# A change to a kernel

A Trainium2 kernel in raw Bass. Each change is traced through the code before it is run; then its result is given, and at the end why.

## The inputs

From the reference program:

~~~python
D_MODEL = 2048
BATCH = 1
SEQ = 256
DEPTH = 2
CHUNK = 64
Q_BLOCK = 128
N_A = DEPTH // 2
N_B = DEPTH - N_A
RWKV_HEAD = 64
RWKV_HEADS = D_MODEL // RWKV_HEAD
DECAY_LORA = max(32, int(round(1.8 * D_MODEL ** 0.5 / 32)) * 32)
AAA_LORA = max(32, int(round(1.8 * D_MODEL ** 0.5 / 32)) * 32)
GN_EPS = 64e-5
DIFF_HEADS = D_MODEL // 256
DIFF_HEAD_DIM = D_MODEL // DIFF_HEADS // 2
SUBLN_EPS = 1e-5
DEEPNORM_ALPHA = (2.0 * DEPTH) ** 0.25
DEEPNORM_BETA = (8.0 * DEPTH) ** -0.25
LN_EPS = 1e-5
DEPTH_2 = 1
N_META = 16
POOL_WIDTH = D_MODEL // 2
POOL_WINDOWS = (2, 4, 8, 16)
N_POOL_GROUPS = len(POOL_WINDOWS)
POOL_GROUP_DIM = POOL_WIDTH // N_POOL_GROUPS
CONV_WIDTH = D_MODEL // 2
CONV_KERNEL = 31
D_FF = 4 * D_MODEL
IN_COLS = POOL_WIDTH + 2 * CONV_WIDTH + 2 * D_MODEL
RMS_EPS = 1e-6
_drawn_inputs = setup_inputs
def setup_inputs(seed=0):
    out = dict(first_inputs(seed))
    for name, value in second_inputs(seed + 1).items():
        if name != "x":
            out[name + "_2"] = value
    return out
def setup_inputs(seed=0):
    import zlib
    import numpy as np
    out = dict(_drawn_inputs(seed))
    spreads = {}
    factors = {'a_mu_lora': 5.28,
     'a_w1': 8.0,
     'a_w2': 8.0,
     'a_k_k': 7.893,
     'a_k_a': 5.662,
     'a_gn_g': 5.921,
     'a_gn_b': 22.965,
     'b_lambda': 8.0,
     'b_subln_g': 7.82,
     'ln_b': 3.906,
     'b_dw_2': 3.358,
     'conv_ln_b_2': 6.52}
    for name, (base, spread) in spreads.items():
        noise = np.random.default_rng([zlib.crc32(name.encode()), seed]).standard_normal(out[name].shape)
        drawn = base * np.exp(spread * noise) if base else spread * noise
        out[name] = __import__('jax').numpy.asarray(drawn.astype(out[name].dtype))
    for name, factor in factors.items():
        out[name] = (out[name] * factor).astype(out[name].dtype)
    return out
~~~

## The kernel

This version passes the check below. Parts that the changes do not touch are left out, as marked.

~~~python
from contextlib import ExitStack
import numpy as np
import concourse.bass as bass
from concourse import mybir
F32 = mybir.dt.float32
F32R = mybir.dt.float32r
ALU = mybir.AluOpType
ACT = mybir.ActivationFunctionType
AX = mybir.AxisListType
P = 128
T = 256
C = 2048
KT = C // P
HEADS, N = 32, 64
CH = 64
# ... lines 16 to 19 left out
RING = 4
SLABS = 8
GW = 512
DECAY = float(np.exp(-0.5))
# ... lines 24 to 27 left out
LAM_INIT = 0.8 - 0.6 * float(np.exp(-0.3))
TAPS = 31
FIRST_HEAD, PER = 9, 6
WINDOWS = (2, 4, 8, 16)
CONST = {}
def constants():
# ... lines 34 to 40 stand in the diff
        parts[f"level{lv}"] = ((s // (2 * m) == t // (2 * m)) & ((s // m) % 2 == 1) & ((t // m) % 2 == 0)) * 1.0
    parts["blocks"] = (s // 16 == np.arange(4)[None, :]) * 1.0
    parts["restart"] = np.tile((np.arange(T)[None, :] % CH != 0) * 1.0, (P, 1))
    parts["ones"] = np.ones((P, P))
    at = 0
    for name, a in parts.items():
        CONST[name] = (at, a.shape[1])
        at += a.shape[1]
    return np.ascontiguousarray(np.concatenate(list(parts.values()), 1).astype(np.float32))
CONSTANTS = constants()
def distances():
    q, k = np.arange(2)[None, :, None] * P + np.arange(P)[:, None, None], np.arange(T)[None, None, :]
    return np.where(k // CH <= q // CH, -np.abs(q - k) * 1.0, -1e30).astype(np.float32)
# ... lines 54 to 68 left out
    def do(self, ins, sig=None):
        sig = sig or self.own
        ins.then_inc(sig.sem, 1)
        sig.n += 1
        self.past.append((sig.sem, sig.n))
    def prev(self, back=1):
        self.eng.wait_ge(*self.past[-back])
def program(nc, ins, out):
    ctx = ExitStack()
    with ctx:
# ... lines 79 to 87 left out
        M = sb("M", [P, KT, N])
        gn_row = sb("gn_row", [P, GW])
        gC = sb("gC", [P, KT, T // CH])
        small = sb("small", [P, 256])
# ... lines 92 to 97 left out
        R = sb("regions", [P, 7, 4096])
        ps = ctx.enter_context(nc.psum_tensor("ps", [P, 8, 512], F32))
        ab_dram = nc.dram_tensor("ab_scratch", [CH, 2, 4, HEADS // 2, N], F32)
        gate_dram = nc.dram_tensor("gate_scratch", [P, KT, T], F32)
        def cs(name):
            return cst[:, CONST[name][0]:CONST[name][0] + CONST[name][1]]
        def ve(name, j=None):
            a, n = VEC[name]
            return vec[:, a:a + n] if j is None else vec[:, a + j:a + j + 1]
        def bank(b, n=1):
            return ps[:, b, :] if n == 1 else ps[:, b:b + n, :].rearrange("p b n -> p (b n)")
        raw_loaded = [sem(f"raw_loaded{q}") for q in range(RING)]
# ... lines 110 to 116 stand in the diff
            sqq_ready sq_free accq_ready tile_mm d_ready sq1_ready
            xh_ready n_hi q4_ready th_ready acc_act
            acc_dve extra_loaded meta_loaded grp_loaded lam_ready lam_exp lam_done sc_mm
            sc_read sc_ready e_ready at_ready att_mm attT_ready o_mm ostd_ready on_ready ot_mm ot_ready zb_ready
# ... lines 121 to 123 left out
        S = {n: sem(n) for n in names}
# ... lines 125 to 165 left out
        rk = [by_two(vtmp[1 + i], 2) for i in range(2)]
        tmpA = [R[:, 6, 1024 * i:1024 * (i + 1)] for i in range(4)]
        w1s = R[:, 6, 0:2 * KT * LORA].rearrange("p (a k n) -> p a k n", a=2, k=KT)
        w2s = R[:, 1, :].rearrange("p (a n) -> p a n", a=2)
        xx, xa = KR[:, :, 0, :], (KR[:, :, 1, :], R[:, 4, :].rearrange("p (k t) -> p k t", k=KT))
        hw = [R[:, 6, 3072 + i * T:3072 + (i + 1) * T] for i in range(2)]
        MIXES = ("mu_k", "mu_r", "mu_v", "mu_g")
# ... lines 173 to 179 stand in the diff
        fold_acc, fold_tmp, cmean, accQ, accS = (r6(256, 512), r6(768, 512), r6(1280, T), r6(1536, T),
                                                        r6(1792, T))
        sq1 = [r6(2048 + T * i, T) for i in range(4)]
        sqq, r2 = (r6(3072, 1024), M[:].rearrange("p k n -> p (k n)")), r6(0, T)
        dsum, lnrow = r6(0, T), r6(128, P)
        dg = r6(768, 512).rearrange("p (b a t) -> p b a t", b=2, a=2)
        mean2, msq2, var2, std2, rstd2, nb2 = (small[:, 240 + 2 * i:242 + 2 * i] for i in range(6))
        q4, q4sq = small[:, 252:254], small[:, 254:256]
        lnc = lambda n: lnv[:, 16 * n:16 * n + 16]
        LN_G, LN_B, POST, GG, BG, GP = (0, 1), (2, 3), 4, 5, 6, 7
        EARLY = 8
        four_t = lambda t_: t_.rearrange("p (k t) -> p k t", t=T)
# ... lines 192 to 197 stand in the diff
        AB, Tm, Yl = [R[:, 1, 3072 * i:3072 * i + 1024] for i in range(2)], R[:, 1, 2048:3072], R[:, 1, 1024:2048]
        blocks = lambda t_: t_.rearrange("p (b s t) -> p b s t", b=4, s=16)
        diag, inv, terms = blocks(Tm), blocks(Yl), R[:, 1, 0:1024]
        packed_ab = Tm.rearrange("p (c q t) -> p c q t", c=4, q=HEADS // 2)
# ... lines 202 to 210 left out
        side = lambda p: slice(N * p, N * p + N)
        gsums, gvars, gstd = small[:, 144:160], small[:, 160:176], small[:, 176:192]
# ... lines 213 to 228 left out
        a5 = lambda at, n: R[:, 5, at:at + n]
# ... lines 230 to 237 left out
        sm = lambda at, n: small[:, 64 + at:64 + at + n]
# ... lines 239 to 272 left out
        def split_hi(act, G, q):
            act.wait_ge(raw_loaded[q % RING], 16 * (2 * G + 1 + q // RING))
            if not (isinstance(G, int) and G == 0 and q < RING):
                act.wait_ge(slab_used, SLABS * G + q - RING + 1)
            nc.scalar.activation(whi[:, q % RING], wraw[:, q % RING], ACT.Copy).then_inc(hi_ready, 1)
        def split_lo(dve, G, q):
            dve.wait_ge(hi_ready, SLABS * G + q + 1)
            nc.vector.tensor_tensor(wlo[:, q % RING], wraw[:, q % RING], whi[:, q % RING].bitcast(F32),
                                    ALU.subtract).then_inc(lo_ready, 1)
        def group_slabs(eng, split, G, hook=None, slabs=SLABS, start=0):
            for u in range(start, slabs):
                g, q = (G, RING + u) if u < RING else (G + 1, u - RING)
                if not isinstance(g, int) or g < GROUPS:
                    split(eng, g, q)
                if hook:
                    hook(u)
        def store_out(eng, tb, c):
            cols = slice(c * GW, (c + 1) * GW)
# ... lines 291 to 293 left out
        def _(sp):
            def load_x(i, k0, k1):
                sp.dma_start(xT[:, k0:k1, :], xT_ap[:, k0:k1, 1:T + 1]).then_inc(S[f"x_loaded{i}"], 16)
            def load_group(G, w, col, first=False, w_rest=None, slabs=range(SLABS)):
                v = w.rearrange("(k p) n -> p k n", p=P)
                for q in slabs:
# ... lines 300 to 304 left out
                    if not (first and q < RING):
                        sp.wait_ge(lo_ready, SLABS * G + q - RING + 1)
# ... lines 307 to 341 left out
        def _(pool):
            def load_gain(n):
                for p in range(2):
                    pool.dma_start(gn_rows[n][side(p)].rearrange("t (i m) -> t i m", m=P),
                                   ins["a_gn_g"][0:1].rearrange("o (i a m) -> o a i m", a=2, m=P)[:, p, 4 * n:4 * n + 4]
                                   .broadcast_to([N, 4, P])).then_inc(S["gain_loaded"], 16)
            load_gain(0)
            pool.wait_ge(S["rk_bc"], 4)
# ... lines 350 to 352 left out
            def load_ab(c):
                for p in range(2):
                    pool.dma_start(AB[c % 2][side(p), :].rearrange("p (q n) -> p q n", n=N), ab_dram[:, p, c]).then_inc(S["ab_loaded"], 16)
# ... lines 356 to 377 left out
            pool.dma_start(lam, ins["b_lambda"][0:1].rearrange("o a n -> o (a n)").broadcast_to([P, 512]).rearrange("p (a n) -> p a n", a=4)).then_inc(S["extra_loaded"], 16)
# ... lines 379 to 381 left out
            pool.dma_start(rowsB[:, 0, :], ins["g_pre_mix_2"][0:1, :].broadcast_to([P, C])).then_inc(S["meta_loaded"], 16)
# ... lines 383 to 386 left out
            pool.dma_start(grow, ins["g_post_mlp_2"][0:1, :].broadcast_to([P, C])).then_inc(S["extra_loaded"], 16)
        @block.tensor
        def _(pe):
            mm = nc.tensor.matmul
# ... lines 391 to 396 left out
            def ws_group(G, outs, n, xh, xl, x_ready=None, hook=None, half_hook=None, slabs=SLABS):
                for q in range(slabs):
                    pe.wait_ge(lo_ready, SLABS * G + q + 1)
# ... lines 400 to 413 left out
            def wm_group(G, outs, xh, xl, first=True, last=True, x_ready=None, k0=0, hook=None, ready=S["xs_ready"]):
                for q in range(SLABS):
                    pe.wait_ge(lo_ready, SLABS * G + q + 1)
                    for kk in range(2):
# ... lines 418 to 420 left out
                        for tb in range(2):
                            c = slice(tb * P, (tb + 1) * P)
# ... lines 423 to 427 left out
            def wm_last(G, outs, xh, xl, k0):
                at = [(q, kk, tb) for q in range(RING) for kk in range(2) for tb in range(2)]
                at += [(q, kk, tb) for tb in range(2) for q in range(RING, SLABS) for kk in range(2)]
                for q, kk, tb in at:
                    if kk == tb == 0:
                        pe.wait_ge(lo_ready, SLABS * G + q + 1)
# ... lines 434 to 438 left out
            ones, one = cs("ones"), cs("ones")[:, 0:1]
            def keep_warm(n, b, lhs=cs("ones"), rhs=cs("ident")):
                for _ in range(n):
                    mm(ps[:, b, 0:P], lhs, rhs, start=True, stop=True)
            block = lambda t_, tb: t_[:, tb * P:(tb + 1) * P]
            def last_group(G, xh, xl, hook, after):
                outs = [ps[:, b, 0:T] for b in (2, 3, 6, 7)]
                ws_group(G, [(o, True) for o in outs], T, xh, xl, hook=hook, slabs=SLABS - 2)
                for b in range(4):
                    c = slice(b * P, (b + 1) * P)
                    for q in (SLABS - 2, SLABS - 1):
                        if b == 0:
                            pe.wait_ge(lo_ready, SLABS * G + q + 1)
# ... lines 452 to 457 left out
            def token_sums(i, centred):
                def after(b):
# ... lines 460 to 463 left out
                    if centred:
                        for tb in range(2):
                            mm(ps[:, 0, tb:tb + 1], block(dsum, tb), one, start=tb == 0, stop=False, skip_group_check=True)
                    for tb in range(2):
                        mm(ps[:, 5, 2 + tb:3 + tb], block(accQ, tb), one, start=tb == 0, stop=False, skip_group_check=True)
                    for tb in range(2):
                        mm(ps[:, 5, 2 + tb:3 + tb], block(sq1[2], tb), one, start=False, stop=False, skip_group_check=True)
                    if centred:
                        pe.wait_ge(S["d_ready"], 4 * i + 4)
                        for tb in range(2):
                            m_ = mm(ps[:, 0, tb:tb + 1], block(H[:, 15, :], tb), one, start=False, stop=True, skip_group_check=True)
                        m_.then_inc(S["stat_mm"], 1)
                    pe.wait_ge(S["sq1_ready"], 4 * i)
                    for tb in range(2):
                        m_ = mm(ps[:, 5, 2 + tb:3 + tb], block(sq1[3], tb), one, start=False, stop=True, skip_group_check=True)
                    m_.then_inc(S["stat_mm"], 1)
                return after
            def mean_of(i):
                def hook(q):
                    if q == 1:
                        pe.wait_ge(S["stat_dve"], BY_DVE[f"fold{i}"])
                        mm(ps[:, 4, 0:T], ones, accS, start=True, stop=True).then_inc(S["stat_mm"], 1)
                return hook
            def spread(i, terms):
                for a_, term in enumerate(terms):
                    pe.wait_ge(S["stat_dve"], BY_DVE[f"{term}{i}"])
                    for tb in range(2):
                        m_ = mm(block(ps[:, SPREAD[a_], :], tb), ones, dg[:, tb, a_, :], start=True, stop=True)
                    m_.then_inc(S["stat_mm"], 1)
            by_chunk = lambda name: lambda k: XS[name] + chunk_of[k] + 1
            def lora_z(h):
                if h < 4:
                    return
                for k in range(4 * (h - 4) // 3, 4 * (h - 3) // 3):
# ... lines 498 to 500 left out
                    for i in range(2):
                        m_ = mm(ps[0:LORA, 6 + i, 0:T], w1s[:, i, k, :], xa[i][:, k, :], start=k == 0, stop=k == KT - 1)
                        m_.then_inc(S["lora_z"], 1)
            def lora_zz(q):
                for n_ in (2 * q - 2, 2 * q - 1):
# ... lines 506 to 513 left out
                    for j in (2 * j2, 2 * j2 + 1):
                        m_ = mm(ps[:, 4 + n_ % 4, (j % 2) * T:(j % 2 + 1) * T], w2s[0:LORA, i, j * P:(j + 1) * P],
                                hw[i][0:LORA, :], start=True, stop=True)
                    m_.then_inc(S["lora_zz"], 1)
            pe.wait_ge(S["warm_ready"], 1)
            keep_warm(28, 7, warm, warm)
            for s in range(4):
                if s >= 2:
# ... lines 522 to 535 stand in the diff
                if s < 2:
                    pe.wait_ge(S["kraw_ready"], 3 + s)
                else:
                    pe.wait_ge(S["acc_free_dve"], s - 1)
                ws_group(G0["r"] + s, packed(2 * (s % 2)), T, ahi, alo, (lambda k: XS["r"] + k // 2 + 1) if s == 0 else None,
                         lambda q, s=s: ss(8 * s + q))
# ... lines 542 to 554 stand in the diff
                if g == 0:
# ... lines 556 to 563 stand in the diff
            for s in range(4):
                if s < 2:
                    pe.wait_ge(S["acc_free_dve"], 3 + s)
                else:
                    pe.wait_ge(S["acc_act"], s - 1)
                wm_group(G0["v"] + s, [bank(2 * (s % 2)), bank(2 * (s % 2) + 1)], ahi, alo,
                         x_ready=(lambda k: XS["v"] + k // 2 + 1) if s == 0 else None, hook=rk_hook(s) if s else bc)
            cols = lambda q: slice(q * N, (q + 1) * N)
            def within_tokens(f, o_bank, lhs, rhs, first=True, last=True):
                for i, p in SLOTS:
                    m_ = mm(ps[side(p), o_bank, cols(i)], lhs(f, i, p), rhs(f, i, p), start=first and i == 0, stop=last,
                            skip_group_check=True)
                return m_
            def into_tokens(fs, o_bank, lhs, rhs, first=True, last=True, sig=None):
                for i, p in SLOTS:
                    for f in fs:
                        m_ = mm(ps[side(p), o_bank + f, cols(i)], lhs(f, i, p), rhs(f, i, p), start=first and i == 0, stop=last,
# ... lines 581 to 583 left out
            def into_channels(o_bank, lhs, rhs, first=True, last=True, sig=None):
                for i, p in SLOTS:
                    for f in range(2):
                        m_ = mm(ps[side(f), o_bank + p, cols(i)], lhs(f, i, p), rhs(f, i, p), start=first and i == 0, stop=last,
# ... lines 588 to 590 left out
            flat = lambda t_: lambda f, i, p: t_[side(p), cols(8 * f + i)]
            key = lambda t_, c: lambda f, i, p: t_[side(f), i, c, p, :]
            chan = lambda t_, *at: lambda f, i, p: t_[(side(f), 2 * i + p) + at]
            def level(kind, c, f, lv):
                m_ = (c * 2 + lv - 4) * 2 + f
                ts = slice(c * CH, (c + 1) * CH)
                if kind == "ab":
                    if c > 1:
                        pe.wait_ge(S["ab_ready"], 2 * c - 3 + f)
                    else:
                        pe.wait_ge(S["rk_taken"], 1)
                        pe.wait_ge(S["bcm_ready"], 4)
                    into_tokens((f,), AB_BANK[c], key(Bc, c), chan(KR, 0, ts), sig=S["ab_mm"])
                if kind == "gather":
                    pe.wait_ge(S["ab_ready"], 6)
                    pe.wait_ge(S["ab_packed"], 4)
                    for t in range(16):
                        for p in range(2):
                            m_ = mm(ps[side(p), 6 + t // 8, cols(t % 8)], packed_ab[side(p)].rearrange("p c q t -> p (c q) t")[:, :, t],
                                    cs("ident64")[side(p), :], start=True, stop=True)
                    m_.then_inc(S["blocks_mm"], 1)
                if kind == "scatter":
                    pe.wait_ge(S["inv_ready"], 1)
                    pe.wait_ge(S["blocks_ready"], 1)
                    for t in range(16):
                        for p in range(2):
                            m_ = mm(ps[side(p), 6 + t // 8, cols(t % 8)], inv[side(p)].rearrange("p b s t -> p (b s) t")[:, :, t],
                                    cs("ident64")[side(p), :], start=True, stop=True)
# ... lines 619 to 647 left out
            for it in range(4):
                ts = slice(it * CH, (it + 1) * CH)
                am = lambda a_: lambda f, i, p: AM[side(p), 8 * f + i, a_, :]
                state = lambda f, i, p: M[side(f), 2 * i + p, :]
                value = lambda f, i, p: V[side(p), it, i, cols(f)]
                tok = lambda a_: lambda f, i, p: BKt[side(p), a_, i, cols(f)]
                def turn(t_, o_bank):
                    for i in range(KT // 2):
                        m_ = nc.tensor.transpose(ps[:, o_bank + i // 4, (i % 4) * P:(i % 4 + 1) * P], t_[:, i, it].rearrange("p a t -> p (a t)"), cs("ident"))
# ... lines 657 to 659 left out
                for n_ in range(2):
# ... lines 661 to 666 left out
                    for i, p in SLOTS[8 * n_:8 * n_ + 8]:
                        for f in range(2):
                            m_ = mm(ps[side(p), 2 + 2 * n_ + f, (i % 4) * P:(i % 4 + 1) * P].rearrange("p (a t) -> p a t", a=2),
                                    Kc[side(f), i, it, p, :], KR[side(f), 2 * i + p, :, ts], start=True, stop=True)
# ... lines 671 to 719 left out
            def lnv_turn(q):
                if q == 3:
                    pe.wait_ge(S["row_loaded"], 80)
                    nc.tensor.transpose(ps[:, 6, 0:80], lnrow[0:80, :], cs("ident")[0:80, 0:80]).then_inc(S["stat_mm"], 1)
# ... lines 724 to 789 left out
                            m_ = nc.tensor.transpose(ps[:, 6, n_ * P:(n_ + 1) * P], attn[:, n_ * P:(n_ + 1) * P], cs("ident"))
# ... lines 791 to 916 left out
                            m_ = nc.tensor.transpose(block(ps[:, 4 + 2 * (c % 2) + tb, :], k % 4), block(H[:, k, :], tb), cs("ident"))
                    m_.then_inc(S["stat_mm"], 1)
            for half in range(2):
# ... lines 920 to 932 left out
                def down_pair(i, s, parts):
# ... lines 934 to 936 left out
                        for part in parts:
# ... lines 938 to 947 left out
        def _(act):
            a = nc.scalar.activation
            st = Steps(act, S["act_step"])
            sig = {k: Signal(v) for k, v in S.items()}
            act.dma_start(vec[:, 0:HEAD_VEC], ins["vectors"][:, 0:HEAD_VEC]).then_inc(S["vec_loaded"], 16)
            def part(stage, u):
                if stage:
                    act.wait_ge(S["xs_ready"], SLABS * stage + max(u - 1, 0))
                for k in (2 * u, 2 * u + 1):
                    if stage == 0 and k in (0, 2, 4, 8):
                        act.wait_ge(S[f"x_loaded{(0, 2, 4, 8).index(k)}"], 16)
                    st.do(a(mixed(stage, k), xT[:, k, :], ACT.Copy, scale=rest(MIXES[stage], k)), sig["xp_ready"] if k % 2 else None)
            def mix_hi(stage, u):
                act.wait_ge(S["xm_ready"], SLABS * stage + u + 1)
                st.do(a(ahi[:, 2 * u:2 * u + 2, 0:T], mixed_pair(stage, u), ACT.Copy), sig["xa_hi"])
# ... lines 963 to 973 left out
            for u in range(RING):
                part(0, u + 1)
                split_hi(act, 0, u)
# ... lines 977 to 1001 left out
            for s in range(4):
                G = G0["k"] + s
                mix_r = next_mix(1, s)
                group_slabs(act, split_hi, G, (first_group, lora_loads, sigmoids, lambda u: (sigmoids(8 + u), mix_r(u)))[s]
                            if s != 2 else lambda u: (sigmoids(u), mix_r(u)))
                act.wait_ge(slab_used, SLABS * (G + 1))
                for i in range(2):
                    st.do(a(as_tiles(Kc[:, 2 * s + i]), in_tiles(four_t(bank(2 * (s % 2) + i))), ACT.Copy),
                          sig["kraw_ready"] if i else None)
                if s == 1:
                    act.wait_ge(S["lora_z"], 2 * KT)
                    st.do(a(hw[0][0:LORA, :], ps[0:LORA, 6, 0:T], ACT.Tanh), sig["lora_h"])
                    st.do(a(hw[1][0:LORA, :], ps[0:LORA, 7, 0:T], ACT.Copy), sig["lora_h"])
            act.wait_ge(S["dec_done"], 1)
            st.do(a(gC[:], KR[:, :, 1, CH - 1::CH], ACT.Exp, scale=-DECAY))
            def key_part(t):
# ... lines 1018 to 1020 left out
                j4 = slice(4 * g, 4 * g + 4)
                cum = KR[:, j4, 1, :]
                if w == 0:
                    if g:
                        act.wait_ge(S["kp_dve"], 2 * g - 1)
                    for i in range(2):
                        st.do(a(as_tiles(by_two(tmpA[2], 2)[:, i]), in_tiles(cum[:, 2 * i:2 * i + 2, :]), ACT.Exp, scale=DECAY),
# ... lines 1028 to 1030 left out
                if w == 2:
                    if g:
                        act.wait_ge(S["kp_dve"], 2 * g)
                    for b in range(4):
                        st.do(a(tile_of(by_two(tmpA[3], 2), b), tile_of(Bc, 4 * g + b), ACT.Identity, scale=ve("k_a", 4 * g + b),
                                bias=ka1[:, 4 * g + b:4 * g + b + 1]), sig["kp_act"] if b == 3 else None)
                if w == 3:
                    if g:
                        act.wait_ge(S["ss_done"], g)
                    for b in range(4):
                        st.do(a(chunks(tmpA[1][:, b * T:(b + 1) * T]), tile_of(Kc, 4 * g + b), ACT.Square, scale=ve("k_k", 4 * g + b)),
                              sig["sq_ready"] if b == 3 else None)
# ... lines 1043 to 1053 stand in the diff
                    key_part(8 * s + u)
# ... lines 1055 to 1070 stand in the diff
                for c in range(4):
                    for p in range(2):
                        st.do(a(V[side(p), c, 2 * s:2 * s + 2, :],
                                ps[side(c % 2), 2 * (s % 2) + c // 2, :].rearrange("t (i a m) -> t i a m", i=2, a=2)[:, :, p], ACT.Copy),
                              sig["acc_act"] if c == 3 and p else None)
            def bonus(c, h0, h1):
                if c == 0 and h0 == 0:
# ... lines 1078 to 1080 left out
                for h in range(h0, h1):
                    i, f = divmod(h, 2)
                    at = KT * c + h
                    st.do(a(bonus_of(c)[:, h * N:(h + 1) * N], V[:, c, i, f * N:(f + 1) * N], ACT.Identity, scale=rk_sums[:, at:at + 1],
                            bias=v_mean[:, at:at + 1]),
                          sig["bonus_ready"] if h == HEADS // 2 - 1 else None)
            def take_ab(c):
                if c == 0:
                    act.wait_ge(S["xs_ready"], XS["z"])
                for f in range(2):
                    act.wait_ge(S["ab_mm"], 2 * c + f + 1)
                    st.do(a(TTs[:, c, f * GW:(f + 1) * GW], bank(AB_BANK[c] + f), ACT.Copy, scale=-1.0), sig["ab_ready"])
            def store_ab(c):
                act.wait_ge(S["ab_ready"], 2 * c + 2)
                for p in range(2):
                    act.dma_start(ab_dram[:, p, c], TTs[side(p), c, :].rearrange("p (q n) -> p q n", n=N)).then_inc(S["ab_stored"], 16)
            def take_blocks():
                act.wait_ge(S["blocks_mm"], 1)
                st.do(a(diag.rearrange("p b s t -> p (b s) t"), bank(6, 2).rearrange("p (t s) -> p s t", t=16), ACT.Copy), sig["blocks_ready"])
            def place_blocks():
                act.wait_ge(S["blocks_mm"], 2)
                act.wait_ge(S["ab_stored"], 128)
                for b in range(4):
                    st.do(a(TTs.rearrange("p c (q n) -> p (c q) n", n=N)[:, :, 16 * b:16 * b + 16], bank(6, 2).rearrange("p (t h) -> p h t", t=16),
                            ACT.Copy, scale=cs("blocks")[:, b:b + 1]), sig["blocks_ready"])
# ... lines 1106 to 1117 left out
            for s in range(4):
                G = G0["g"] + s
                group_slabs(act, split_hi, G, g_hook(s))
                act.wait_ge(slab_used, SLABS * (G + 1))
# ... lines 1122 to 1128 left out
            def gn_sqrt(i, h0=0, h1=16):
# ... lines 1130 to 1132 left out
                st.do(a(gstd[:, h0:h1], gvars[:, h0:h1], ACT.Sqrt), sig["gn_std"])
            for it in range(4):
                for u in range(4 if it < 3 else 0):
# ... lines 1136 to 1138 left out
                    st.do(a(BKt[:, u // 2, 4 * (u % 2):4 * (u % 2) + 4, :], bank(u).rearrange("p (i m) -> p i m", i=4), ACT.Copy), sig["tok_ready"])
# ... lines 1140 to 1143 left out
                for f in range(2):
                    act.wait_ge(S["w_mm"], 2 * it + f + 1)
                    st.do(a(Wt[:, f * GW:(f + 1) * GW], bank(f), ACT.Copy), sig["w_sb"])
                if it:
                    gn_sqrt(it - 1)
                for f in range(2):
                    act.wait_ge(S["u_mm"], 2 * it + f + 1)
                    st.do(a(U[:, f * GW:(f + 1) * GW], bank(2 + f), ACT.Copy, scale=-1.0), sig["u_sb"])
                    if it == 3 and f == 0:
                        bonus(3, 10, 13)
                for f in range(2):
                    act.wait_ge(S["y_mm"], 2 * it + f + 1)
                    st.do(a(Yn[:, it, :].rearrange("p (i f n) -> p i f n", f=2, n=N)[:, :, f, :],
                            bank(4 + f).rearrange("p (i n) -> p i n", n=N), ACT.Copy), sig["y_sb"])
# ... lines 1158 to 1160 left out
            def z_hi(j2):
                act.wait_ge(S["z_f"], j2 + 1)
                st.do(a(ahi[:, 2 * j2:2 * j2 + 2, 0:T], zt[j2 % 4].rearrange("p (b t) -> p b t", b=2), ACT.Copy), sig["z_hi"])
            for j2 in range(7):
# ... lines 1165 to 1167 left out
                if 3 <= j2 < 6:
                    split_hi(act, G0["wout"], j2 + 1)
            z_hi(7)
            split_hi(act, G0["wout"], 7)
            def mean_hook(i):
                def hook(u):
                    if u == 0:
                        act.wait_ge(S["stat_mm"], MM[f"mean{i}"])
                        st.do(a(cmean, ps[:, 4, 0:T], ACT.Copy, scale=1.0 / (12 * P)), sig["stat_act"])
# ... lines 1177 to 1266 left out
            def evac_stage(name, n, evac, hook=None, start=0):
                for s in range(n):
                    G = G0[name] + s
                    group_slabs(act, split_hi, G, (lambda u, s=s: hook(8 * s + u)) if hook else None, start=start if s == 0 else 0)
                    act.wait_ge(slab_used, SLABS * (G + 1))
# ... lines 1272 to 1317 left out
            def four_hi(src_, k0, c, ready, n, done, G):
                act.wait_ge(ready, n)
                act.wait_ge(slab_used, SLABS * G + (k0 + 4 * c) // 2 + 2)
# ... lines 1321 to 1464 left out
            def residual(t):
# ... lines 1466 to 1469 left out
                if t in (42, 46, 50, 54):
                    c = (t - 42) // 4
                    act.wait_ge(S["stat_mm"], MM[f"turn{c}"])
                    st.do(a(Htok[:, :, c * GW:(c + 1) * GW], ps[:, 4 + 2 * (c % 2):6 + 2 * (c % 2), :], ACT.Copy), sig["th_ready"])
            for half in range(2):
                evac_stage(f"up{half}", 8, lambda s: up_evac(half, s), None if half else residual, start=0 if half else 4)
                for s in range(8):
                    group_slabs(act, split_hi, G0[f"down{half}"] + s, squared(s // 2 - 1) if half and s >= 2 and s % 2 else None)
            for tb in range(2):
# ... lines 1479 to 1482 left out
                st.do(a(rstd_[:, tb:tb + 1], rsm[:, tb:tb + 1], ACT.Sqrt, bias=eps6), sig["sstd"])
# ... lines 1484 to 1486 left out
        def _(dve):
            tt, ts_, stt = nc.vector.tensor_tensor, nc.vector.tensor_scalar, nc.vector.scalar_tensor_tensor
            st = Steps(dve, S["dve_step"])
# ... lines 1490 to 1492 left out
            st.do(ts_(lnv[:, 0:64], vec[:, 0:64], -1.0, 1.0, ALU.mult, ALU.add), sig["rest_ready"])
            st.do(ts_(ka1, ve("k_a"), -1.0, 1.0, ALU.mult, ALU.add))
# ... lines 1495 to 1501 left out
            def mix_lo(stage, u):
                k2 = slice(2 * u, 2 * u + 2)
# ... lines 1504 to 1523 left out
            def first_group(u):
# ... lines 1525 to 1529 left out
                k4 = slice(4 * u - 16, 4 * u - 12)
                if u == RING:
                    st.do(ts_(xx[:, :, 0:1], xT[:, :, 0:1], -1.0, None, ALU.mult))
# ... lines 1533 to 1536 left out
            def scans(u):
                if u < 3 or u > 6:
                    return
                for j in range(4 * u - 12, 4 * u - 8):
                    dve.wait_ge(S["lora_s1"], j + 1)
                    st.do(nc.vector.tensor_tensor_scan(KR[:, j, 1, :], cs("restart"), KR[:, j, 0, :], 0.0, ALU.mult, ALU.add),
                          sig["dec_done"] if j == KT - 1 else None)
            for s in range(4):
# ... lines 1545 to 1547 left out
                group_slabs(dve, split_lo, G0["k"] + s,
                            (first_group, lambda u: lora_in(2 * u + 6, 2 * u + 7) if u < 5 else None, lambda u: (scans(u), mix_r(u)), mix_r)[s])
            def key_part(t):
# ... lines 1551 to 1553 left out
                j4 = slice(4 * g, 4 * g + 4)
                keys = R[:, 5, 1024 * g:1024 * (g + 1)]
                st.prev()
                if w == 0:
                    dve.wait_ge(S["kp_act"], 3 * g + 1)
                    st.do(tt(tmpA[0], keys, tmpA[2], ALU.mult), sig["kp_dve"])
# ... lines 1560 to 1565 left out
                if w == 2:
                    dve.wait_ge(S["lora_s1"], 2 * KT)
                    dve.wait_ge(S["kp_act"], 3 * g + 3)
                    for j in range(4 * g, 4 * g + 4):
                        st.do(stt(tile_of(Bc, j), tile_of(Bc, j), ve("k_k", j), tile_of(by_two(tmpA[0], 2), j % 4), ALU.mult, ALU.mult))
                if w == 3:
                    dve.wait_ge(S["sq_ready"], g + 1)
                    st.do(tt(keys, tmpA[3], tmpA[0], ALU.mult), sig["kp_dve"])
            def r_hook(s):
                mix_v = next_mix(2, s)
                def hook(u):
                    key_part(8 * s + u)
# ... lines 1578 to 1586 stand in the diff
                j4 = slice(4 * s, 4 * s + 4)
                dve.wait_ge(slab_used, SLABS * (G0["r"] + s + 1))
                dve.wait_ge(S["gi_ready"], s + 1)
                st.do(tt(KR[:, j4, 1, :], KR[:, j4, 1, :], ps[:, 2 * (s % 2):2 * (s % 2) + 2, :].rearrange("p b (c t) -> p (b c) t", c=2), ALU.mult),
                      sig["acc_free_dve"])
# ... lines 1592 to 1598 stand in the diff
                          sig["bcm_ready"] if i else None)
            def rk_terms(s):
                if s >= 2:
                    dve.wait_ge(S["rk_bc"], s - 1)
                for b in range(4):
                    st.do(stt(tile_of(rk[s % 2], b), tile_of(Kc, 4 * s + b), ve("r_k", 4 * s + b), chunks(KR[:, 4 * s + b, 1, :]),
                              ALU.mult, ALU.mult), sig["rk_ready"] if b == 3 else None)
            def v_hook(s):
                mix_g = next_mix(3, s)
                def hook(u):
                    if s == 0 and u in (2, 4, 6):
                        unit_keys(u // 2 - 1)
                    if s == 1 and u == 0:
                        unit_keys(3)
                    if u == 1:
# ... lines 1614 to 1620 stand in the diff
                group_slabs(dve, split_lo, G0["v"] + s, v_hook(s))
            def heads(t_, h=16):
                return t_.rearrange("p (h n) -> p h n", h=h)
            def y_of(i):
                return heads(Yn[:, i, :])
            def gn_variance(i, n_=0, h0=0, h1=16):
# ... lines 1627 to 1635 left out
                st.do(ts_(gvar, gvar, 1.0 / N, GN_EPS, ALU.mult, ALU.add), sig["gn_var"])
            def gn_part2(i, n_=0, h0=0, h1=16):
                dve.wait_ge(S["gn_std"], i + n_ + 1)
                st.prev()
                st.do(nc.vector.reciprocal(gsums[:, h0:h1], gstd[:, h0:h1]))
                st.prev()
                y = y_of(i)[:, h0:h1, :]
                st.do(tt(y, y, gsums[:, h0:h1].unsqueeze(2).broadcast_to([P, h1 - h0, N]), ALU.mult))
                st.prev()
                dve.wait_ge(S["gain_loaded"], 64)
                for n in range(h0 // 8, (h1 + 7) // 8):
                    at, end = max(h0, 8 * n), min(h1, 8 * n + 8)
                    y_ = y_of(i)[:, at:end, :]
                    st.do(tt(y_, y_, heads(gn_rows[n], 8)[:, at - 8 * n:end - 8 * n, :], ALU.mult))
# ... lines 1650 to 1652 left out
            def pack_ab(c):
                dve.wait_ge(S["ab_ready"], 2 * c + 2)
                for b in range(4):
                    x_, w_ = heads(TTs[:, c, :])[:, :, 16 * b:16 * b + 16], cs("blocks")[:, b:b + 1]
# ... lines 1657 to 1659 left out
                    else:
                        st.do(ts_(packed_ab[:, c], x_, w_, None, ALU.mult))
            def centre_values(s):
                dve.wait_ge(S["acc_act"], s + 1)
                v_ = V[:, :, 2 * s:2 * s + 2, :].rearrange("p c i (f n) -> p c (i f) n", n=N)
# ... lines 1665 to 1667 left out
                st.do(ts_(mean, mean, 1.0 / N, None, ALU.mult))
                st.prev()
                st.do(tt(v_, v_, mean.unsqueeze(3).broadcast_to([P, 4, 4, N]), ALU.subtract), sig["v_centred"])
                if s == 3:
                    st.prev()
                    st.do(tt(v_mean, v_mean, rk_sums, ALU.mult), sig["v_centred"])
            def substitute(t):
# ... lines 1675 to 1679 left out
                st.do(tt(prod, inv[:, :, 0:t, 0:t], diag[:, :, 0:t, t].unsqueeze(2).broadcast_to([P, 4, t, t]), ALU.mult))
                st.prev()
                st.do(nc.vector.tensor_reduce(inv[:, :, 0:t, t], prod, AX.X, ALU.add), sig["inv_ready"] if t == 15 else None)
            def first_turn(c, f):
                fs = slice(f * GW, (f + 1) * GW)
# ... lines 1685 to 1689 left out
            def level(kind, c, f, lv):
                m_ = (c * 2 + lv - 4) * 2 + f
                fs = slice(f * GW, (f + 1) * GW)
                if kind == "y":
# ... lines 1694 to 1698 left out
                    st.do(tt(heads(Yl[:, fs], 8), heads(bank(4 + f), 8), cs(f"level{lv}").unsqueeze(1).broadcast_to([P, 8, CH]), ALU.mult),
# ... lines 1700 to 1723 left out
            for s in range(4):
                group_slabs(dve, split_lo, G0["g"] + s, g_hook(s))
            def state(it):
                for p in range(2):
# ... lines 1728 to 1733 left out
                    st.do(tt(new, add, gC[:, p::2, it].unsqueeze(2).broadcast_to([P, 8, N]), ALU.mult), sig["m_sb"])
# ... lines 1735 to 2193 left out
            for half in range(2):
# ... lines 2195 to 2198 left out
                for s in range(4):
                    for part in range(2):
                        G = G0[f"down{half}"] + 2 * s + part
# ... lines 2202 to 2204 left out
                    dve.wait_ge(slab_used, SLABS * (G + 1))
# ... lines 2206 to 2262 left out
~~~

## The check

Each version is built for the chip and then run in the instruction-level simulator with its race detector on. The run must end, and the outputs must be finite and agree with the reference within bounds. A version can fail by a data race, a semaphore race, a deadlock, NaN or inf, wrong values, a read of memory that it has not written, or a refusal by the build. The simulator fills memory that was never written with NaN and refuses most reads of bytes that still belong to an earlier tile. The race detector takes semaphore waits and drains, with what follows from them, as order. Queue order serves between TensorE's matmuls and transposes, except in the row-tile case below; on another engine it does not order a compute instruction's write after an earlier compute instruction's read, whatever the distance. It also counts as data races, when nothing orders them, two engines on one PSUM bank and 32-partition quadrant, reads included; two matmuls from different row tiles of one tiling mode into one bank and quadrant; and two Pool instructions in which different Q7 cores both read or both write the same 16 partitions, the cores being counted from each operand's start partition. A wait on an engine's compute instruction covers its earlier compute instructions. Most reads of SBUF or PSUM bytes last written under another tensor's name are refused, padding included.

## Change 1, to the kernel above

~~~diff
--- before.py
+++ after.py
@@ -34,7 +34,7 @@
     p = np.arange(P)
     s, t = (p % CH)[:, None], np.arange(CH)[None, :]
     parts = {"ident": np.eye(P), "ident64": (s == t) * 1.0}
-    parts["sel2"] = (p[:, None] // N == np.arange(2)[None, :]) * 1.0
+    parts["sel2"] = (p[:, None] // N == np.arange(32)[None, :]) * 1.0
     parts["causal"] = np.concatenate([(s < t), (s <= t)], 1) * 1.0
     for lv in (4, 5):
         m = 1 << lv
@@ -110,7 +110,7 @@
         hi_ready, lo_ready, slab_used = sem("hi_ready"), sem("lo_ready"), sem("slab_used")
         names = """vec_loaded params_loaded x_loaded0 x_loaded1 x_loaded2 x_loaded3 w1_loaded lora_loaded rest_ready xp_ready
             xm_ready xa_ready xa_hi xs_ready lora_z lora_h lora_zz lora_s1 dec_done kraw_ready kp_act kp_dve acc_free_dve
-            act_step dve_step gi_ready ss_done sq_ready rn_ready rnr_ready rnx_ready rnx_bc bcm_ready rk_ready rk_bc rk_taken gain_loaded
+            act_step dve_step gi_ready ss_done sq_ready rn_ready rnr_ready rnx_bc bcm_ready rk_ready rk_bc rk_taken gain_loaded
             bonus_ready late_loaded0 late_loaded1 silu_ready gate_stored ab_mm ab_ready ab_stored ab_loaded ab_packed inv_ready inv_ones v_centred ks_fixed blocks_mm blocks_ready am_mm am_ready first_mm state_mm tok_mm tok_ready lv_y lv_ysb lv_z
             lv_m lv_t gn_var gn_std warm_ready w_mm w_sb u_mm u_sb y_mm y_sb m_mm m_sb yn_ready zt_mm z_f
             z_hi row_loaded out_stored x_reloaded stat_mm stat_act stat_dve
@@ -173,7 +173,8 @@
         rest = lambda mu, k: lnv[:, VEC[mu][0] + k:VEC[mu][0] + k + 1]
         HEAD_VEC = VEC["w_dw"][0]
         rk_sums, v_mean = small[:, 0:64], lnv[:, 64:128]
-        rn, ka1 = small[:, 0:64].rearrange("p (b h) -> p b h", b=2), small[:, 128:144]
+        rn, ka1 = tmpA[1].rearrange("p (g t) -> p g t", g=4), small[:, 128:144]
+        rn_sums = ps[:, 6:8, :].rearrange("p a (g t) -> p (a g) t", g=2)
         H = R[:, 4, :].rearrange("p (k t) -> p k t", k=KT)
         xre = R[:, 5, :].rearrange("p (k t) -> p k t", k=KT)
         r6 = lambda at, n: R[:, 6, at:at + n]
@@ -192,6 +193,8 @@
         gate_at = [four_t(R[:, 0, 0:EARLY * T]), four_t(R[:, 2, 0:(KT - EARLY) * T])]
         late = lambda at, j: at[j // EARLY][:, j % EARLY:j % EARLY + 2, :].rearrange("p k t -> p (k t)")
         zt = [R[:, 3, 512 * i:512 * (i + 1)] for i in range(4)]
+        def rn_halves(i):
+            return ps[:, 4:8, i * T:(i + 1) * T]
         def wk(at, n):
             return work[:, at:at + n]
         TTs = R[:, 0, :].rearrange("p (c n) -> p c n", c=4)
@@ -522,14 +525,13 @@
                     pe.wait_ge(S["kraw_ready"], s - 1)
                 ws_group(G0["k"] + s, packed(2 * (s % 2)), T, ahi, alo, (lambda k: k // 2 + 1) if s == 0 else None,
                          {2: lora_zz, 3: lambda q: lora_zz(8 + q)}.get(s), lora_z if s == 1 else None)
+            row4 = lambda b: slice(32 * b, 32 * b + 32)
             def ss(t):
                 for g, at in enumerate(SS_AT):
                     if t == at:
                         pe.wait_ge(S["sq_ready"], g + 1)
                         for b in range(4):
-                            for tb in range(2):
-                                m_ = mm(ps[:, 6, tb * HEADS + 8 * g + 2 * b:][:, 0:2],
-                                        tmpA[1][:, b * T + tb * P:b * T + (tb + 1) * P], cs("sel2"), start=True, stop=True)
+                            m_ = mm(rn_sums[row4(b), g, :], cs("sel2"), tmpA[1][:, b * T:(b + 1) * T], start=True, stop=True)
                         m_.then_inc(S["ss_done"], 1)
             pe.wait_ge(S["params_loaded"], 32)
             for s in range(4):
@@ -542,13 +544,13 @@
             def bc(q):
                 if q % 2:
                     g = q // 2
-                    pe.wait_ge(S["rnx_ready"], g + 1)
+                    if g == 0:
+                        pe.wait_ge(S["rnr_ready"], 1)
                     if g >= 2:
                         pe.wait_ge(S["bcm_ready"], g - 1)
                     for b in range(4):
-                        for tb in range(2):
-                            m_ = nc.tensor.transpose(ps[:, 4 + 2 * (g % 2) + b // 2, (b % 2) * T + tb * P:][:, 0:P],
-                                                     tmpA[g][:, (tb * 4 + b) * P:(tb * 4 + b + 1) * P], cs("ident"))
+                        m_ = mm(rn_halves(g % 2)[:, b, :], cs("ident")[row4(b), 32 * b:32 * b + 2].unsqueeze(2).broadcast_to([32, 2, N]),
+                                rn[row4(b), g, :], start=True, stop=True)
                     m_.then_inc(S["rnx_bc"], 1)
             def rk_products(g):
                 pe.wait_ge(S["rk_ready"], g + 1)
@@ -556,8 +558,10 @@
                     pe.wait_ge(S["bcm_ready"], 4)
                 for c in range(4):
                     for i in range(2):
-                        at = 2 * (KT // 2 * c + 2 * g + i)
-                        m_ = mm(ps[:, 6, at:at + 2], rk[g % 2][:, i, c].rearrange("p a t -> p (a t)"), cs("sel2"), start=True, stop=True)
+                        at = KT // 2 * c + 2 * g + i
+                        for h in range(2):
+                            for a in range(2):
+                                m_ = mm(ps[side(a), 6 + h, at:at + 1], rk[g % 2][side(h), i, c, a, :], ones[side(h), 0:1], start=True, stop=True)
                 m_.then_inc(S["rk_bc"], 1)
             def rk_hook(s):
                 return lambda q: rk_products(s - 1) if q == 2 else rk_products(3) if (s, q) == (3, 5) else None
@@ -1043,11 +1047,6 @@
                 if w == 4:
                     act.wait_ge(S["kp_act"], 3 * g + 2)
                     st.do(a(cum, cum, ACT.Exp, scale=-DECAY), sig["gi_ready"])
-            def spread_rn(g):
-                if g == 0:
-                    act.wait_ge(S["rnr_ready"], 1)
-                st.do(a(tmpA[g].rearrange("p (b h n) -> p b h n", b=2, h=8),
-                        rn[:, :, 8 * g:8 * g + 8].unsqueeze(3).broadcast_to([P, 2, 8, N]), ACT.Copy), sig["rnx_ready"])
             def r_hook(s):
                 mix_v = next_mix(2, s)
                 def hook(u):
@@ -1055,16 +1054,14 @@
                     mix_v(u)
                     if (s, u) == (2, 5):
                         act.wait_ge(S["ss_done"], 4)
-                        st.do(a(small[:, 0:64], ps[:, 6, 0:64], ACT.Sqrt), sig["rn_ready"])
-                    if (s, u) == (2, 7):
-                        spread_rn(0)
+                        st.do(a(rn, rn_sums, ACT.Sqrt), sig["rn_ready"])
                 return hook
             for s in range(4):
                 group_slabs(act, split_hi, G0["r"] + s, r_hook(s))
             for s in range(4):
                 G = G0["v"] + s
                 mix_g = next_mix(3, s)
-                group_slabs(act, split_hi, G, (lambda u: spread_rn(u + 1) if u < 3 else None) if s == 0 else mix_g)
+                group_slabs(act, split_hi, G, None if s == 0 else mix_g)
                 act.wait_ge(slab_used, SLABS * (G + 1))
                 if s == 0:
                     act.wait_ge(S["rnx_bc"], 4)
@@ -1578,9 +1575,9 @@
                     mix_v(u)
                     if (s, u) == (2, 6):
                         dve.wait_ge(S["rn_ready"], 1)
-                        st.do(ts_(small[:, 0:64], small[:, 0:64], 1e-12, None, ALU.max))
+                        st.do(ts_(rn, rn, 1e-12, None, ALU.max))
                         st.prev()
-                        st.do(nc.vector.reciprocal(small[:, 0:64], small[:, 0:64]), sig["rnr_ready"])
+                        st.do(nc.vector.reciprocal(rn, rn), sig["rnr_ready"])
                 return hook
             for s in range(4):
                 group_slabs(dve, split_lo, G0["r"] + s, r_hook(s))
@@ -1592,7 +1589,7 @@
             def unit_keys(g):
                 j4 = slice(4 * g, 4 * g + 4)
                 dve.wait_ge(S["rnx_bc"], g + 1)
-                bcst = ps[:, 4 + 2 * (g % 2):6 + 2 * (g % 2), :].rearrange("p b (c t) -> p (b c) t", c=2)
+                bcst = rn_halves(g % 2)
                 st.do(tt(KR[:, j4, 0, :], KR[:, j4, 0, :], bcst, ALU.mult))
                 for i in range(2):
                     st.do(tt(as_tiles(Bc[:, 2 * g + i]), as_tiles(Bc[:, 2 * g + i]), in_tiles(bcst[:, 2 * i:2 * i + 2, :]), ALU.mult),
@@ -1614,7 +1611,7 @@
                         rk_terms(s)
                     if (s, u) == (3, 6):
                         dve.wait_ge(S["rk_bc"], 4)
-                        st.do(nc.vector.tensor_copy(rk_sums, ps[:, 6, 0:64]), sig["rk_taken"])
+                        st.do(nc.vector.tensor_copy(rk_sums.rearrange("p (n h) -> p h n", h=2), ps[:, 6:8, 0:32]), sig["rk_taken"])
                     mix_g(u)
                 return hook
             for s in range(4):
~~~

### Trace

1. Hunks in order.
- `constants`: `sel2` grows from 2 to 32 columns, so later `CONST` offsets move by 30 floats (120 bytes per partition).
- `names`: the semaphore `rnx_ready` goes.
- `rn` moves from `small[:, 0:64]` to `tmpA[1]` as [P, 4, 256]; `rn_sums` views banks 6 and 7 as [P, 4, 256].
- `rn_halves(i)` views `ps[:, 4:8, i * T:(i + 1) * T]`.
- `ss`: sums become [32, 256] outputs at partitions 32b, banks 6 and 7.
- `bc`: transposes become matmuls from 32-row slices into `rn_halves(g % 2)`; the wait on `rnx_ready` becomes one wait on `rnr_ready`.
- `rk_products`: four K=64 matmuls per (c, i), into banks 6 + h.
- Scalar side: `spread_rn` is removed and Sqrt covers `rn_sums`.
- Vector side: max and reciprocal run on `rn`, `unit_keys` reads `rn_halves(g % 2)`, and the `rk_sums` copy reads two banks.

2. `sel2`: does the sum land where wanted? Column n is 1 where p // 64 == n, so columns 0 and 1 are the halves and columns 2 to 31 are zero. `mm(rn_sums[row4(b), g, :], cs("sel2"), tmpA[1][:, b * T:(b + 1) * T], ...)` has K=128, M=32, N=256. For g=0, b=0 it writes partitions 0 to 31 of bank 6, columns 0 to 255. For g=1, b=2 it writes partitions 64 to 95 of bank 6, columns 256 to 511. For g=3, b=3 it writes partitions 96 to 127 of bank 7, columns 256 to 511. All 128 partitions are written, zeros included. Each group is a single start/stop matmul. The Trainium skill's PSUM page says that `first_mm` clears bits and not data, so g=1 leaves g=0's sums intact.

3. Is bank 7 free when `ss` writes it? Its earlier user is `lora_zz`, at `ps[:, 4 + n_ % 4, ...]`, read in the k stage by the `sigmoids` hooks on the scalar engine. `ss` waits `pe.wait_ge(S["sq_ready"], g + 1)`, and that increment comes from the scalar engine's r stage, after all those hooks. A wait on a compute instruction covers the engine's earlier compute instructions, so this closes.

4. Is `rn` in `tmpA[1]` safe? The squares there are read by `ss`. The overwrite follows `act.wait_ge(S["ss_done"], 4)`, after all 16 sum matmuls. The vector engine waits `rn_ready` 1, applies max, then `st.prev()`, then reciprocal signalling `rnr_ready`. The 30 zero rows of each block give 0, then 1e-12, then 1e12, which is finite; against a zero selector they add 0. The tensor engine waits `rnr_ready` 1 at g = 0, which serves its later trips. The scalar engine still waits `rnx_bc` 4 before its V evacuation. The printed lines show no writer of `tmpA[1]` in between.

5. Does `bc` compute the right broadcast? The stationary operand is `cs("ident")[row4(b), 32 * b:32 * b + 2]` repeated 64 times, so column 64a + n is 1 only at row 32b + a. The output [128, 256] at bank 4 + b therefore holds `rn[32b + a, g, t]` for channel 64a + n, tile 4g + b. `unit_keys` takes `KR[:, j4, 0, :]` against [P, 4, 256] in the same tile order. Values and shapes agree. The row tile is b and the bank is 4 + b, so different row tiles never share a bank.

6. Which banks do successive g use, and what separates the two engines there? Formerly g=0 and g=2 used banks 4 and 5, while g=1 and g=3 used 6 and 7. Now:
- g=0: banks 4, 5, 6, 7, columns 0 to 255.
- g=1: banks 4, 5, 6, 7, columns 256 to 511.
- g=2 and g=3 repeat the two halves.

The double buffer is now by half of a bank, not by bank. The Trainium skill's PSUM page says that two engines on one bank and quadrant collide at disjoint columns too.

7. Does anything keep `bc` of g=1 away from `unit_keys(0)`? The tensor engine's waits are `if g == 0: pe.wait_ge(S["rnr_ready"], 1)` and `if g >= 2: pe.wait_ge(S["bcm_ready"], g - 1)`; g=1 has none. It runs at q=3 of the first v group, and slab q=3's `lo_ready` is produced in the preceding group (u=7 gives G+1, q=3), before any `unit_keys`. The vector engine's reader waits `dve.wait_ge(S["rnx_bc"], g + 1)`, which is 1 for g=0, so it does not wait for g=1 to finish.

8. Could the slab handshake order them indirectly? `unit_keys(0)` runs at u=2 of s=0, after `split_lo` of slab q=6. That needs `hi_ready` for q=6, and `split_hi` waits `slab_used` at 8G + 6 - 4 + 1 = 8G + 3, which covers slabs 0, 1 and 2. The `bc` call at q=3 belongs to the next slab, so it is not covered. In the other direction, the tensor engine at q=3 needs only 8G + 4 on `lo_ready`, issued before u=2. `rk_terms(0)` at u=1 adds no wait on `rk_bc`, since that applies for s >= 2. The body of `next_mix` is left out, but its call `mix_g(u)` stands after `unit_keys` at u=2. The printed lines give no order in either direction.

9. Later trips. g=2 waits `bcm_ready` 1, so `unit_keys(0)` is finished, but `unit_keys(1)` needs only `rnx_bc` 2. It runs at u=4, after slab (G+1, 0), whose `slab_used` need is 8G + 5, covering q=0 to 4. g=2 writes at q=5, so the same banks meet again. g=3 waits `bcm_ready` 2, and `unit_keys(2)` needs `rnx_bc` 3, so that pair is also open. Three pairs are unordered on banks 4 to 7.

10. `rk_products`: the stationary operand `rk[g % 2][side(h), i, c, a, :]` is [64, 64] and the moving one is `ones[side(h), 0:1]`. Output goes to `ps[side(a), 6 + h, at:at + 1]`, with `at` from 0 to 8*3 + 6 + 1 = 31. Row tile h has its own bank, so no row-tile clash arises. The copy `rk_sums.rearrange("p (n h) -> p h n", h=2)` from `ps[:, 6:8, 0:32]` restores index 2n + h. Bank 7 is free because `pe.wait_ge(S["bcm_ready"], 4)` precedes the first of these products and covers all four `unit_keys`.

11. Removed waits: every `rnx_ready` producer and its one printed consumer go together, so no wait is left without an increment. `rn_ready`, `rnr_ready`, `rnx_bc` and `bcm_ready` keep their counts (1, 1, 4, 4).

12. Weighing: arithmetic, lifetimes and semaphore counts hold. The fault is the move from alternating bank pairs to alternating halves of the same four banks while the waits still suit separate banks. The first open pair is `bc` g=1 writing banks 4 to 7 against `unit_keys(0)` reading them. The race detector counts that as a data race from missing order, whatever the column ranges. The forecast is a PSUM bank conflict reported as a data race.

Verdict before the run: it fails with a data race (chance of passing: 5 in 100).

### Result

The version was refused by the build.

~~~text
AssertionError: matmul: the stationary operand (lhsT) lowers to [[868, 32], [1, 2], [0, 64]], which must be a [K, M] pattern with exactly one free dimension (got 3 dims including the partition dim); slice or rearrange lhsT so its free dims merge (the compiler back end: "RHS AP can only have one free dimension")
  line 391, in program: @block.tensor
  line 573, in _: wm_group(G0["v"] + s, [bank(2 * (s % 2)), bank(2 * (s % 2) + 1)], ahi, alo,
  line 430, in wm_group: hook(q)
  line 552, in bc: m_ = mm(rn_halves(g % 2)[:, b, :], cs("ident")[row4(b), 32 * b:32 * b + 2].unsqueeze(2).broadcast_to([32, 2, N]),
~~~

## Trying a fix

The message refuses the stationary operand of `bc`, which lowers to [[868, 32], [1, 2], [0, 64]]. The 868 is the row of `cst` and 32 the rows of `row4(b)`; [1, 2] are the two columns of `cs("ident")`, and [0, 64] their repeat over `N`. The steps 1 and 0 cannot merge, so two free dimensions remain where exactly one is allowed. The change's `.unsqueeze(2).broadcast_to([32, 2, N])` set this off. One matmul per head half `a`, with one column repeated 64 times into `side(a)`, leaves only [0, 64] and needs no new constant. The stationary operands in the printed `ss` and `rk_products` have one free dimension. Behind the refusal stands the race of steps 7 and 9: every `bc` shares banks 4 to 7, so from g=1 it needs `bcm_ready` at g, not g - 1.

~~~diff
--- before.py
+++ after.py
@@ -547,9 +547,10 @@
                     if g == 0:
                         pe.wait_ge(S["rnr_ready"], 1)
-                    if g >= 2:
-                        pe.wait_ge(S["bcm_ready"], g - 1)
+                    if g >= 1:
+                        pe.wait_ge(S["bcm_ready"], g)
                     for b in range(4):
-                        m_ = mm(rn_halves(g % 2)[:, b, :], cs("ident")[row4(b), 32 * b:32 * b + 2].unsqueeze(2).broadcast_to([32, 2, N]),
-                                rn[row4(b), g, :], start=True, stop=True)
+                        for a in range(2):
+                            m_ = mm(rn_halves(g % 2)[side(a), b, :], cs("ident")[row4(b), 32 * b + a:32 * b + a + 1].broadcast_to([32, N]),
+                                    rn[row4(b), g, :], start=True, stop=True)
                     m_.then_inc(S["rnx_bc"], 1)
             def rk_products(g):
~~~

Each stationary operand becomes [32, 64] with one free dimension, and both halves of a bank come from one row tile. `unit_keys(g - 1)` now ends before `bc` of g writes. Its slab needs are `slab_used` 8G + 3, 8G + 5 and 8G + 7, met before the hooks at q=3, 5 and 7, so a deadlock is unlikely. Left-out `next_mix` waits, a limit on a step of 0, and unseen uses of `tmpA[1]` remain as risks. Chance of passing: 74 in 100.

The patched version passed the check.

The run confirms that the build accepts one repeated column as the stationary operand and that the added waits bring no deadlock; nothing ran on a chip. The patch cures the refusal. That the race was real is not proven, since no run had the new matmuls without the new waits. The waits give up the overlap of `bc` at g with `unit_keys(g - 1)`. That slab counts are met before the hooks rests on left-out lines of `wm_group`.

## Why change 1 failed

The deciding rule, a stationary operand with exactly one free dimension, comes from the message. Two free dimensions merge only if the outer step equals the inner step times the inner count; here 1 is not 0 × 64. Before the change, `spread_rn` wrote the repeated values out to `tmpA[g]`, and the transposes read contiguous slices of it. For the banks, two engines on one bank and quadrant need an order whatever the columns; alternating bank pairs kept neighbouring trips apart.

The trace in hindsight. Step 5 stopped short. What it says of the values, "column 64a + n is 1 only at row 32b + a" and "Values and shapes agree", is right, but it did not check whether the operand is legal. Writing the slice as step and count pairs would have shown the two free dimensions. The removed `spread_rn` was a hint, since it materialised a broadcast.

Step 12 went wrong in its forecast of a data race: it ranked the bank conflict of steps 6 to 9 first and weighed no rule of the build, though a build refusal comes before any race. No run tested that conflict; by the printed waits, three pairs are unordered: g=1 with `unit_keys(0)`, g=2 with `unit_keys(1)`, g=3 with `unit_keys(2)`. The patched version orders all three, because each `bc` from g=1 waits `bcm_ready` g, which `unit_keys(g - 1)` signals with its last read of the banks.

To carry over. When a change gives a matmul a new view as its stationary operand, above all a sliced and broadcast one, write out its step and count pairs and check that the free dimensions merge into one before checking the values.
